# A change to a kernel

A Trainium2 kernel in Tile. Each change is traced through the code before it is run; then its result is given, and at the end why.

## The inputs

From the reference program:

~~~python
D_MODEL = 1024
BATCH = 1
SEQ = 256
DEPTH = 2
GRID_W = 64
CTX_LEN = 256
HEAD_DIM = 64
EPS = 1e-6
NEG = -1e30
N_MOD = 6
SCALE = HEAD_DIM ** -0.5
ROPE_HALF = HEAD_DIM // 2
ROPE_AXIS_FREQS = ROPE_HALF // 2
ROPE_THETA = 10000.0
SWA_Q_HEADS = 8
SWA_KV_HEADS = 2
SWA_GROUP = SWA_Q_HEADS // SWA_KV_HEADS
WINDOW = 128
BLOCK = 128
SWA_WIDTH = SWA_Q_HEADS * HEAD_DIM
SWA_KV_WIDTH = SWA_KV_HEADS * HEAD_DIM
DIFF_HEADS = 4
DIFF_V_DIM = 2 * HEAD_DIM
DIFF_QK_WIDTH = DIFF_HEADS * 2 * HEAD_DIM
DIFF_WIDTH = DIFF_HEADS * DIFF_V_DIM
ATTN_IN = SWA_WIDTH + 2 * SWA_KV_WIDTH + 2 * DIFF_QK_WIDTH + DIFF_WIDTH
POOL_WINDOWS = (2, 4, 8, 16)
POOL_GROUPS = 4
POOL_WIDTH = D_MODEL // 2
POOL_GDIM = POOL_WIDTH // POOL_GROUPS
LRU_WIDTH = D_MODEL // 2
LRU_BLOCKS = 8
LRU_BDIM = LRU_WIDTH // LRU_BLOCKS
CONV_W = 4
CONV_LEFT = CONV_W // 2
LRU_C = 8.0
REC_IN = POOL_WIDTH + 2 * LRU_WIDTH
MIX_WIDTH = SWA_WIDTH + DIFF_WIDTH
PEER_HEADS = 8
PEER_NKEYS = 128
PEER_QDIM = 256
~~~

The reference program's inputs, by name, type and shape:

~~~text
x: float32 [1, 256, 1024]
c: float32 [1, 1024]
ctx: float32 [1, 256, 1024]
c_ctx: float32 [1024]
w_mod: float32 [2, 1024, 6144]
b_mod: float32 [2, 6144]
norm_mix: float32 [2, 1024]
norm_ffn: float32 [2, 1024]
w_out: float32 [2, 1024, 1024]
attn_w_in: float32 [1, 1024, 2304]
swa_sink: float32 [1, 8]
diff_lambda: float32 [1, 4, 64]
diff_subln: float32 [1, 128]
rec_w_in: float32 [1, 1024, 1536]
pool_w: float32 [1, 4, 128, 128]
pool_scale: float32 [1, 512]
lru_conv_w: float32 [1, 4, 512]
lru_conv_b: float32 [1, 512]
lru_wa: float32 [1, 2, 8, 64, 64]
lru_ba: float32 [1, 2, 512]
lru_wx: float32 [1, 2, 8, 64, 64]
lru_bx: float32 [1, 2, 512]
lru_lambda: float32 [1, 2, 512]
peer_wq: float32 [2, 1024, 2048]
peer_subkeys: float32 [2, 8, 2, 128, 128]
peer_u: float32 [2, 16384, 1024]
peer_v: float32 [2, 16384, 1024]
final_norm: float32 [1024]
~~~

## The kernel

This version passes the check below. Parts that the changes do not touch are left out, as marked.

~~~python
import math
from contextlib import ExitStack
import concourse.bass as bass
import concourse.tile as tile
from concourse import mybir
F32 = mybir.dt.float32
F32R = mybir.dt.float32r
BF16 = mybir.dt.bfloat16
F16 = mybir.dt.float16
I32 = mybir.dt.int32
U32 = mybir.dt.uint32
AF = mybir.ActivationFunctionType
OP = mybir.AluOpType
AX = mybir.AxisListType
PSUM = bass.MemoryType.PSUM
DRAM = bass.MemoryType.DRAM
D = 1024
P = 128
C = D // P
LC = 256
LL = 256
T = LC + LL
EPS = 1e-6
HD = 64
SC = HD ** -0.5
LAM0 = 0.8 - 0.6 * math.exp(0.0)
NK = 128
TOPK = 16
HEADS = 8
JB = 8
TG = 16
WSC = 2.0 ** 14
PACE = 1.04
XU = 20
KT = 3
NPQ = 8
NPB = 20
NQL = 3
NBL = 6
LOW = -3.0e38
POOLW = (2, 4, 8, 16)
class Trunk:
    def __init__(self, tc, a):
        self.tc, self.nc, self.a = tc, tc.nc, a
        self.es = ExitStack()
    def pool(self, es, name, bufs=1, space=None, **kw):
        if space is not None:
            kw["space"] = space
        return es.enter_context(self.tc.tile_pool(name=name, bufs=bufs, **kw))
    def setup(self):
# ... lines 51 to 53 left out
        self.hp = self.pool(self.es, "acts")
        self.sm = self.pool(self.es, "small", 2)
        self.dram = self.pool(self.es, "scratch", 1, DRAM)
        self.ct = k.tile([P, C, 2], F32, name="ct")
        nc.sync.dma_start(self.ct, a["ccT"])
        self.XT = k.tile([P, C, T], F32, name="XT")
        nc.scalar.activation(self.ct, self.ct, AF.Silu)
        self.bm = k.tile([P, 2, 48], F32, name="bm")
        nc.gpsimd.dma_start(self.bm, a["bmod"])
        self.nw = k.tile([P, 5, C], F32, name="nw")
        nc.gpsimd.dma_start(self.nw, a["norms"])
        it = k.tile([P, P], F32, name="it")
        nc.gpsimd.iota(it, pattern=[[1, P]], base=0, channel_multiplier=-1,
                       allow_small_or_imprecise_dtypes=True)
        self.ident = k.tile([P, P], F32, name="ident")
        nc.vector.tensor_scalar(self.ident, it, 0.0, None, op0=OP.is_equal)
        self.iota = k.tile([P, P], F32, name="iota")
        nc.gpsimd.iota(self.iota, pattern=[[1, P]], base=0, channel_multiplier=0,
                       allow_small_or_imprecise_dtypes=True)
        self.iota16 = k.tile([P, P], F16, name="iota16")
        nc.vector.tensor_copy(self.iota16, self.iota)
        self.ones1 = k.tile([P, 1], F32, name="ones1")
        nc.vector.memset(self.ones1, 1.0)
        self.mv = [k.tile([P, 48, 2], F32, name=f"mv{l}") for l in range(2)]
    def mod_dots(self, l, n, ss=(0, 1)):
        nc = self.nc
        r = self.mp.tile([P, D], F32, tag="wm", name="wm", bufs=2)
        nc.sync.dma_start(r, self.a["wmodT"][l, n])
        for s in ss:
            j = self.mp.tile([P, D], F32, tag="modjunk", name="mj", bufs=1)
            nc.vector.scalar_tensor_tensor(j, r, 1.0, self.cb[:, s], op0=OP.mult, op1=OP.mult,
                                           accum_out=self.mv[l][:, n, s:s + 1])
    def mod_first(self, ps):
        nc = self.nc
        acc = [ps.tile([P, 2, T], F32, tag="S", name=f"macc{i}") for i in range(2)]
        for c in range(C):
            for x in range(2):
                r = self.w.tile([P, D], F32, tag="raw", name="wm0", bufs=4)
# ... lines 92 to 98 left out
    def mod_pool(self, es, l):
        nc = self.nc
        self.mp = self.pool(es, f"modp{l}", side="right")
        self.cb = self.mp.tile([P, 2, D], F32, name="cb")
        nc.sync.dma_start(self.cb, bass.AP(tensor=self.a["cc"].tensor, offset=self.a["cc"].offset,
                                           ap=[[0, P], [1, 2 * D]]))
        nc.scalar.activation(self.cb, self.cb, AF.Silu)
    def mod_first_fin(self, ps):
        nc, acc = self.nc, self.macc
        row = self.hp.tile([2, 4, T], F32, tag="hl", name="mrow")
        for x in range(2):
            for y in range(2):
                if y:
                    nc.vector.tensor_copy(row[:, x * 2 + y], acc[x][:2, y])
                else:
                    nc.scalar.activation(row[:, x * 2 + y], acc[x][:2, y], AF.Copy)
        pt = ps.tile([P, 16, 2], F32, tag="sm", name="pmt")
        for n in range(16):
            nc.tensor.transpose(pt[:, n], row[:, n // 4, (n % 4) * P:(n % 4 + 1) * P], self.ident[:2, :2])
        nc.vector.tensor_copy(self.mv[0][:, :16], pt)
        for m in range(2):
            self.mod_fin(0, m)
    def mod_fin(self, l, m, ss=(0, 1)):
        nc = self.nc
        v = self.mv[l][:, m * 8:m * 8 + 8, ss[0]:ss[-1] + 1]
        b = self.bm[:, l, m * 8:m * 8 + 8][:, :, None].to_broadcast([P, 8, len(ss)])
        nc.vector.tensor_tensor(v, v, b, op=OP.add)
        if m in (1, 4):
            w = self.nw[:, (l if m == 1 else 2 + l)][:, :, None].to_broadcast([P, 8, len(ss)])
            nc.vector.tensor_scalar(v, v, 1.0, None, op0=OP.add)
            nc.vector.tensor_tensor(v, v, w, op=OP.mult)
    def mvec(self, l, m, c, s):
        return self.mv[l][:, m * 8 + c, s:s + 1]
    def rsqrt(self, y, x):
        V = self.nc.vector
        V.tensor_scalar(y.bitcast(I32), x.bitcast(I32), -0.5, 1597463007.0, op0=OP.mult, op1=OP.add)
        t = self.sm.tile(list(y.shape), F32, tag="rt", name="rt")
        for _ in range(3):
            V.tensor_tensor(t, y, y, op=OP.mult)
            V.scalar_tensor_tensor(t, t, -0.5, x, op0=OP.mult, op1=OP.mult)
            V.scalar_tensor_tensor(y, t, 1.5, y, op0=OP.add, op1=OP.mult)
    def sq_acc(self, tot, c, t0, t1, eng=None):
        nc, n = self.nc, t1 - t0
        sq = tot if c == 0 else self.tp.tile([P, LL], F32, tag="tot", name="sq", bufs=4)[:, :n]
        nc.scalar.activation(sq, self.XT[:, c, t0:t1], AF.Square)
        if c:
            (eng or nc.vector).tensor_tensor(tot, tot, sq, op=OP.add)
    def new_tot(self):
        return self.tp.tile([P, LL], F32, tag="tot", name="tot", bufs=4)
    def norm_rs(self, pq, tot, start=True):
        nc, n = self.nc, tot.shape[-1]
        nt = n // P
        for i in range(nt):
            nc.tensor.matmul(pq[:, i:i + 1], tot[:, i * P:(i + 1) * P], self.ones1, start=start, stop=True,
                             skip_group_check=not start)
        ms = self.sm.tile([P, nt], F32, tag="ms", name="ms")
        nc.vector.tensor_scalar(ms, pq, 1.0 / D, EPS, op0=OP.mult, op1=OP.add)
        rs = self.sm.tile([P, nt], F32, tag="rs", name="rs")
        self.rsqrt(rs, ms)
        return rs
    def norm_rb(self, np_, pb, rs, start=True):
        nc, nt = self.nc, rs.shape[-1]
        for i in range(nt):
            nc.tensor.matmul(pb[:, i * P:(i + 1) * P], rs[:, i:i + 1].to_broadcast([P, P]), self.ident,
                             start=start, stop=True, skip_group_check=not start)
        rb = np_.tile([P, nt * P], F32, tag="rb", name="rb")
        nc.vector.tensor_copy(rb, pb)
        return rb
    def norm_bcast(self, ps, np_, t0, t1, tot=None):
        nc, n = self.nc, t1 - t0
        if tot is None:
            tot = np_.tile([P, n], F32, tag="tot", name="tot")
            for c in range(C):
                sq = tot if c == 0 else np_.tile([P, n], F32, tag="hy", name="sq", bufs=3)
                nc.scalar.activation(sq, self.XT[:, c, t0:t1], AF.Square)
                if c:
                    nc.vector.tensor_tensor(tot, tot, sq, op=OP.add)
        rs = self.norm_rs(ps.tile([P, n // P], F32, tag="sm", name="pq"), tot)
        return self.norm_rb(np_, ps.tile([P, n], F32, tag="mm", name="pb"), rs)
    def h_tiles(self):
        return (self.hp.tile([P, C, T], F32R, tag="hh", name="hh"),
                self.hp.tile([P, C, T], F32R, tag="hl", name="hl"))
    def make_h(self, ps, l, half, t0, t1, out=None, o0=0, mid=None, tot=None):
        nc, n = self.nc, t1 - t0
        with ExitStack() as es:
            np_ = self.pool(es, f"norm{l}{half}{t0}")
            rb = self.norm_bcast(ps, np_, t0, t1, tot)
            if mid:
                mid()
            h = out or self.h_tiles()
            for c in range(C):
                self.h_chunk(np_, l, half, c, h, rb, t0, t1, o0)
        return tuple(x[:, :, o0:o0 + n] for x in h)
    def h_chunk(self, np_, l, half, c, h, rb, t0, t1, o0, dve=(2, 5)):
        nc, n = self.nc, t1 - t0
        hh, hl = (x[:, c, o0:o0 + n] for x in h)
        y = np_.tile([P, n], F32, tag="hy", name="hy", bufs=3)
# ... lines 196 to 201 left out
        if dve:
            nc.vector.tensor_copy(hh, y)
        else:
            nc.scalar.activation(hh, y, AF.Copy)
        (nc.vector if c in dve else nc.gpsimd).tensor_tensor(hl, y, hh.bitcast(F32), op=OP.subtract)
    def split(self, hi, lo, x):
        self.nc.scalar.activation(hi, x, AF.Copy)
        self.nc.vector.tensor_tensor(lo, x, hi.bitcast(F32), op=OP.subtract)
    def load_split(self, src, lo_engine=None, hi_dve=False):
        nc = self.nc
        r = self.w.tile([P, D], F32, tag="raw", name="wr", bufs=4)
        nc.sync.dma_start(r, src)
        hi = self.w.tile([P, D], F32R, tag="whi", name="whi", bufs=3)
        lo = self.w.tile([P, D], F32R, tag="wlo", name="wlo", bufs=3)
        if hi_dve:
            nc.vector.tensor_copy(hi, r)
        else:
            nc.scalar.activation(hi, r, AF.Copy)
        (lo_engine or nc.vector).tensor_tensor(lo, r, hi.bitcast(F32), op=OP.subtract)
        return hi, lo
    def mm3(self, out, w, h, t0, t1, cs=range(C)):
        nc = self.nc
        (whi, wlo), (hh, hl) = w, h
        for c in cs:
            s = slice(c * P, (c + 1) * P)
            nc.tensor.matmul(out, whi[:, s], hh[:, c, t0:t1], start=c == 0, stop=False)
            nc.tensor.matmul(out, whi[:, s], hl[:, c, t0:t1], start=False, stop=False)
            nc.tensor.matmul(out, wlo[:, s], hh[:, c, t0:t1], start=False, stop=c == C - 1)
    def w_out(self, ps, l, mix, t0, t1):
        nc, n = self.nc, t1 - t0
        for d in range(C):
            w = self.load_split(self.a["w_out"][l, d])
            p = ps.tile([P, n], F32, tag="mm", name="po")
            self.mm3(p, w, mix, 0, n)
            for s in range(2):
                u0, u1 = max(t0, s * LC), min(t1, (s + 1) * LC)
                if u0 < u1:
                    x = self.XT[:, d, u0:u1]
                    nc.vector.scalar_tensor_tensor(x, p[:, u0 - t0:u1 - t0], self.mvec(l, 2, d, s), x,
                                                   op0=OP.mult, op1=OP.add)
    def attention(self):
        nc, a = self.nc, self.a
        with ExitStack() as es:
            ps = self.pool(es, "psA", 2, PSUM)
            self.mod_first(ps)
            h = self.make_h(ps, 0, 0, 0, T, mid=lambda: self.mod_first_fin(ps))
            ap = self.pool(es, "attn")
            cos = ap.tile([P, LL], F32, name="cos")
            sin = ap.tile([P, LL], F32, name="sin")
            msk = ap.tile([P, 2, P], BF16, name="msk")
            ib = ap.tile([P, P], BF16, name="ib")
            nc.vector.tensor_copy(ib, self.ident)
            nc.gpsimd.dma_start(cos, a["cos"])
            nc.gpsimd.dma_start(sin, a["sin"])
            nc.gpsimd.dma_start(msk, a["mask"])
            sink = ap.tile([P, 8], F32, name="sink")
            nc.gpsimd.dma_start(sink, bass.AP(tensor=a["sink"].tensor, offset=a["sink"].offset,
                                            ap=[[0, P], [1, 8]]))
            sub = ap.tile([P, P], F32, name="sub")
            nc.gpsimd.dma_start(sub, bass.AP(tensor=a["subln"].tensor, offset=a["subln"].offset,
                                           ap=[[0, P], [1, P]]))
            with ExitStack() as es2:
                wk = self.pool(es2, "projw", 2)
                self.mod_pool(es2, 0)
                lv = self.mp.tile([P, 4, HD], F32, name="lv")
                nc.gpsimd.dma_start(lv, bass.AP(tensor=a["dlam"].tensor, offset=a["dlam"].offset,
                                                ap=[[0, P], [1, 4 * HD]]))
                self.project(ps, ap, wk, h, cos, sin)
                e2 = ap.tile([P, 2], F32, name="e2")
                for i in range(2):
                    j = wk.tile([P, HD], F32, tag="lj", name="lj")
                    nc.vector.scalar_tensor_tensor(j, lv[:, 2 * i], 1.0, lv[:, 2 * i + 1], op0=OP.mult,
                                                           op1=OP.mult, accum_out=e2[:, i:i + 1])
                nc.scalar.activation(e2, e2, AF.Exp)
                nlam = ap.tile([P, 1], F32, name="nlam")
                nc.vector.tensor_tensor(nlam, e2[:, 1:2], e2[:, 0:1], op=OP.subtract)
                nc.vector.tensor_scalar(nlam, nlam, -LAM0, None, op0=OP.add)
                nc.vector.tensor_scalar(sub, sub, 1.0 - LAM0, None, op0=OP.mult)
            for m in range(2, 5):
                self.mod_fin(0, m)
            self.hf = self.h_tiles()
            mix = tuple(x[:, :, LC:] for x in self.hf)
            cst = (sink, msk, ib, sub, nlam)
            wk = self.pool(es, "attw", 2)
            for _ in self.att_seg(ps, wk, 0, mix, cst):
                pass
            self.w_out(ps, 0, mix, 0, LC)
            hc = self.make_h(ps, 0, 1, 0, LC, self.hf)
            f = self.u_fill(ps, hc)
            for _ in self.att_seg(ps, wk, 1, mix, cst):
                next(f, None)
            self.w_out(ps, 0, mix, LC, T)
            for _ in f:
                pass
            self.make_h(ps, 0, 1, LC, T, self.hf, LC)
    def u_step(self, ps, l, j, h, t0, t1, raw=False):
        nc, n = self.nc, t1 - t0
        w = self.load_split(self.a["uT"][l, j], nc.gpsimd, raw)
        p = ps.tile([P, n], F32, tag="mm", name="pu")
        self.mm3(p, w, h, t0, t1)
        g = self.w.tile([P, T], F32, tag="gel", name="gel", bufs=3)[:, :n]
        nc.scalar.activation(g, p, AF.Copy if raw else AF.Gelu)
        nc.scalar.dma_start(self.Gd[l][j][:, t0:t1], g)
    def u_fill(self, ps, h):
        for j in range(XU):
            self.u_step(ps, 0, j, h, 0, LC, True)
            yield
    def project(self, ps, ap, wk, h, cos, sin):
        nc, a = self.nc, self.a
        qk = []
        vt = ap.tile([P, 4, 4, P], F32, name="vt")
        vh = ap.tile([P, 4, 4, HD], F32R, name="vh")
        vl = ap.tile([P, 4, 4, HD], F32R, name="vl")
        for x in (vh, vl):
            nc.gpsimd.memset(x.bitcast(F32), 0.0)
        rest = [(0, n) for n in range(16, 40)]
        for nt in range(18):
            w = self.load_split(a["w_in"][nt], nc.gpsimd)
            p = ps.tile([P, T], F32, tag="mm", name="pp")
            self.mm3(p, w, h, 0, T)
            if nt < 13:
                hi = ap.tile([P, T], F32R, name=f"qh{nt}")
                lo = ap.tile([P, T], F32R, name=f"ql{nt}")
                qk.append((hi, lo))
                self.split(hi[:, :LC], lo[:, :LC], p[:, :LC])
                sw = wk.tile([P, LL], F32, tag="sw", name="sw")
                for b in range(4):
                    nc.scalar.activation(sw[b * 32:(b + 1) * 32],
                                         p[(b ^ 1) * 32:(b ^ 1) * 32 + 32, LC:], AF.Copy)
                nc.vector.tensor_tensor(sw, sw, sin, op=OP.mult)
                o = wk.tile([P, LL], F32, tag="ro", name="ro")
                nc.vector.tensor_tensor(o, p[:, LC:], cos, op=OP.mult)
                nc.vector.tensor_tensor(o, o, sw, op=OP.add)
                nc.vector.tensor_copy(hi[:, LC:], o)
                nc.gpsimd.tensor_tensor(lo[:, LC:], o, hi[:, LC:].bitcast(F32), op=OP.subtract)
            else:
                o = wk.tile([P, T], F32, tag="vT", name="vT")
                nc.scalar.activation(o, p, AF.Copy)
                pt = ps.tile([P, 4, P], F32, tag="sm", name="ptv")
                for b in range(4):
                    nc.tensor.transpose(pt[:, b], o[:, b * P:(b + 1) * P], self.ident)
                if nt == 13:
                    self.split(vh[:, :, 0::3], vl[:, :, 0::3], pt.rearrange("p b (i e) -> p b i e", i=2))
                else:
                    nc.vector.tensor_copy(vt[:, :, nt - 14], pt)
            for _ in range(2):
                if rest:
                    self.mod_dots(*rest.pop(0))
        self.vt, self.vs, self.qk = vt, (vh, vl), qk
    def scores(self, ps, tt, pr, nk, cst):
        nc, qk, swa = self.nc, self.qk, pr < 4
        t = slice(tt * P, (tt + 1) * P)
        (qh, ql), (kh, kl) = (qk[pr], qk[4]) if swa else (qk[pr + 1], qk[pr + 5])
        mask = swa and tt >= 2
        S = ps.tile([P, 2, T], F32, tag="S", name="S")[:, :, :nk]
        for n, (x, y) in enumerate(((qh, kh), (qh, kl), (ql, kh))):
            for i in range(2):
                r = slice(i * HD, i * HD + HD)
                nc.tensor.matmul(S[:, i], x[r, t], y[r, :nk], start=n == 0, stop=n == 2 and not mask)
        if mask:
            mb = 3 if tt == 2 else 2
            for i in range(2):
                nc.tensor.matmul(S[:, i, mb * P:(mb + 1) * P], cst[2], cst[1][:, tt - 2], start=False, stop=True)
        return S
    def softmax(self, wk, S, pr, nk, cst):
        nc, swa = self.nc, pr < 4
        mx = wk.tile([P, 2], F32, tag="mx", name="mx", bufs=4)
        nc.vector.tensor_reduce(mx, S, axis=AX.X, op=OP.max)
        if swa:
            sk = cst[0][:, pr:pr + 5:4]
            nc.vector.scalar_tensor_tensor(mx, mx, SC, sk, op0=OP.mult, op1=OP.max)
            nc.vector.tensor_scalar(mx, mx, -1.0, None, op0=OP.mult)
        else:
            nc.vector.tensor_scalar(mx, mx, -SC, None, op0=OP.mult)
        E = wk.tile([P, 2, T], F32, tag="E", name="E")[:, :, :nk]
        sume = wk.tile([P, 2], F32, tag="sume", name="sume", bufs=4)
        for i in range(2):
            nc.scalar.activation(E[:, i], S[:, i], AF.Exp, bias=mx[:, i:i + 1], scale=SC,
                                 accum_out=sume[:, i:i + 1])
        if swa:
            se = wk.tile([P, 2], F32, tag="se", name="se", bufs=4)
            nc.vector.tensor_tensor(se, sk, mx, op=OP.add)
            nc.scalar.activation(se, se, AF.Exp)
            nc.vector.tensor_tensor(sume, sume, se, op=OP.add)
        nc.vector.reciprocal(sume, sume)
        if not swa:
            nc.vector.tensor_tensor(sume[:, 1:2], sume[:, 1:2], cst[4], op=OP.mult)
        nc.vector.tensor_scalar(E[:, 0], E[:, 0], sume[:, 0:1], None, op0=OP.mult)
        if swa:
            nc.vector.tensor_scalar(E[:, 1], E[:, 1], sume[:, 1:2], None, op0=OP.mult)
        else:
            nc.vector.scalar_tensor_tensor(E[:, 0], E[:, 1], sume[:, 1:2], E[:, 0], op0=OP.mult, op1=OP.add)
        return E
    def att_seg(self, ps, wk, seg, mix, cst):
        nc = self.nc
        mh, ml = mix
        nk = LC * (seg + 1)
        nb = nk // P
        vh, vl = self.vs
        def transp(E, i):
            pt = ps.tile([P, 4, P], F32, tag="sm", name="pt")[:, :nb]
            for b in range(nb):
                nc.tensor.transpose(pt[:, b], E[:, i, b * P:(b + 1) * P], self.ident)
            return pt
        for pr in range(4):
            hi = [wk.tile([P, 4, LC], F32R, tag="PTh", name=f"PTh{i}")[:, :nb] for i in range(2)]
            lo = [wk.tile([P, 4, LC], F32R, tag="PTl", name=f"PTl{i}")[:, :nb] for i in range(2)]
            for x in range(2):
                E = self.softmax(wk, self.scores(ps, seg * 2 + x, pr, nk, cst), pr, nk, cst)
                for i in range(2):
                    to = slice(x * P, (x + 1) * P)
                    self.split(hi[i][:, :, to], lo[i][:, :, to], transp(E, i))
                yield
            po = ps.tile([P, LC], F32, tag="mm", name="poT")
            for i in range(2):
                for b in range(nb):
                    first, last = i + b == 0, i + b == nb
                    x, y = vh[:, b, 2 * i:2 * i + 2], vl[:, b, 2 * i:2 * i + 2]
                    nc.tensor.matmul(po, x, hi[i][:, b], start=first, stop=False)
                    nc.tensor.matmul(po, x, lo[i][:, b], start=False, stop=False)
                    nc.tensor.matmul(po, y, hi[i][:, b], start=False, stop=last)
            self.split(mh[:, pr], ml[:, pr], po)
        dn = [wk.tile([P, 4, P], F32, tag="dn", name=f"dn{x}") for x in range(2)]
        ssq = wk.tile([P, 2, 4], F32, tag="ssq", name="ssq")
        for pr in range(4):
            for x in range(2):
                E = self.softmax(wk, self.scores(ps, seg * 2 + x, pr + 4, nk, cst), pr + 4, nk, cst)
                pt = transp(E, 0)
                PT = wk.tile([P, 4, P], F32, tag="PT", name="PT")[:, :nb]
                nc.scalar.activation(PT, pt, AF.Copy)
                pd = ps.tile([P, P], F32, tag="mm", name="pd")
                for b in range(nb):
                    nc.tensor.matmul(pd, PT[:, b], self.vt[:, b, pr], start=b == 0, stop=b == nb - 1)
                nc.scalar.activation(dn[x][:, pr], pd, AF.Copy)
                sj = wk.tile([P, P], F32, tag="sj", name="sj")
                nc.vector.scalar_tensor_tensor(sj, dn[x][:, pr], 1.0, dn[x][:, pr], op0=OP.mult,
                                               op1=OP.mult, accum_out=ssq[:, x, pr:pr + 1])
                yield
        V = nc.vector
        V.tensor_scalar(ssq, ssq, 1.0 / P, EPS, op0=OP.mult, op1=OP.add)
        rs = wk.tile([P, 2, 4], F32, tag="drs", name="drs")
        self.rsqrt(rs, ssq)
        for x in range(2):
            for i in range(4):
                V.scalar_tensor_tensor(dn[x][:, i], dn[x][:, i], rs[:, x, i:i + 1], cst[3], op0=OP.mult, op1=OP.mult)
            pt = ps.tile([P, 4, P], F32, tag="sm", name="ptd")
            for i in range(4):
                nc.tensor.transpose(pt[:, i], dn[x][:, i], self.ident)
            to = slice(x * P, (x + 1) * P)
            self.split(mh[:, 4:8, to], ml[:, 4:8, to], pt)
    def routing(self, l, ps, rp, qpool, h, n, Wd):
        nc, a = self.nc, self.a
        nt = n // P
        sk = rp.tile([P, 16, NK], F32, name="skey")
        nc.sync.dma_start(sk, a["skeys"][l])
        st = [rp.tile([P, 16, NK], F32, name=f"st{i}") for i in range(nt)]
        for hp in range(16):
            w = self.load_split(a["wq"][l, hp])
            p = ps.tile([P, n], F32, tag="mm", name="pq")
            self.mm3(p, w, h, 0, n)
            qT = rp.tile([P, n], F32, tag="qT", name="qT", bufs=2)
            nc.scalar.activation(qT, p, AF.Copy)
            s = ps.tile([P, nt, NK], F32, tag="sm", name="pscore")
            for i in range(nt):
                nc.tensor.matmul(s[:, i], qT[:, i * P:(i + 1) * P], sk[:, hp], start=True, stop=True)
            for i in range(nt):
                if i % 2:
                    nc.scalar.activation(st[i][:, hp], s[:, i], AF.Copy)
                else:
                    nc.vector.tensor_copy(st[i][:, hp], s[:, i])
        yield
        for i in range(nt):
            yield from self.route_tile(l, ps, rp, st[i], i, Wd)
    def route_tile(self, l, ps, rp, s, it, Wd):
        nc = self.nc
        V = nc.vector
        sv = rp.tile([P, 16, TOPK], F32, tag="sv", name="sv")
        si = rp.tile([P, 16, TOPK], U32, tag="si", name="si")
        for hp in range(16):
# ... lines 481 to 484 left out
            V.max_index(si[:, hp, 8:], sv[:, hp, 8:], s[:, hp])
            yield 1.05
        cand = rp.tile([P, HEADS, TOPK, TOPK], F32, tag="cand", name="cand")
        svp = sv.rearrange("p (h x) k -> p h x k", x=2)
        V.tensor_tensor(cand, svp[:, :, 0, :, None].to_broadcast([P, HEADS, TOPK, TOPK]),
                        svp[:, :, 1, None, :].to_broadcast([P, HEADS, TOPK, TOPK]), op=OP.add)
        yield 2.2
        tv = rp.tile([P, HEADS, TOPK], F32, tag="tv", name="tv")
        ti = rp.tile([P, HEADS, TOPK], U32, tag="ti", name="ti")
        for hh in range(HEADS):
# ... lines 495 to 499 left out
            V.max_index(ti[:, hh, 8:], tv[:, hh, 8:], cd)
            yield 1.7
        sif = rp.tile([P, 16, TOPK], F32, tag="sif", name="sif")
        V.tensor_copy(sif, si)
        sifp = sif.rearrange("p (h x) k -> p h x k", x=2)
        ab = rp.tile([P, 2, HEADS, TOPK], U32, tag="ab", name="ab")
        V.tensor_single_scalar(ab[:, 0], ti, 4, op=OP.logical_shift_right)
        V.tensor_single_scalar(ab[:, 1], ti, 15, op=OP.bitwise_and)
        abf = rp.tile([P, 2, HEADS, TOPK], F32, tag="abf", name="abf")
        V.tensor_copy(abf, ab)
        g = rp.tile([P, 3, HEADS, TOPK], F32, tag="g", name="g")
        for x in range(2):
            eq = rp.tile([P, HEADS, TOPK, TOPK], F32, tag="cand", name="eq")
            V.tensor_tensor(eq.rearrange("p h k j -> p (h k) j"),
                            abf[:, x].rearrange("p h k -> p (h k)")[:, :, None].to_broadcast([P, P, TOPK]),
                            self.iota[:, None, :TOPK].to_broadcast([P, P, TOPK]), op=OP.is_equal)
            yield 2.2
            V.tensor_tensor(eq, eq, sifp[:, :, x, None, :].to_broadcast([P, HEADS, TOPK, TOPK]), op=OP.mult)
            yield 2.2
            V.tensor_reduce(g[:, x], eq, axis=AX.X, op=OP.add)
            yield 2.2
        e = g[:, 2]
        V.tensor_tensor(e, tv, tv[:, :, 0:1].to_broadcast([P, HEADS, TOPK]), op=OP.subtract)
        nc.scalar.activation(e, e, AF.Exp)
        z = rp.tile([P, HEADS], F32, tag="z", name="z")
# ... lines 525 to 528 left out
        pt = ps.tile([P, 3, P], F32, tag="sm", name="ptr")
        for x in range(3):
            nc.tensor.transpose(pt[:, x], g[:, x].rearrange("p h k -> p (h k)"), self.ident)
        gT = rp.tile([P, 4, P], F32, tag="gT", name="gT")
        V.tensor_copy(gT[:, :3], pt)
        c16 = rp.tile([P, P], F16, tag="c16", name="c16")
        V.tensor_copy(c16, gT[:, 2])
        V.tensor_tensor(gT[:, 3], gT[:, 2], c16, op=OP.subtract)
        V.tensor_copy(gT[:, 2], c16)
        yield 2.2
        HB = 4
        lag = []
        def flush(x):
            stg, A, B, u0, t0 = x
            for q0 in range(u0, u0 + HB, 4):
                pw = ps.tile([P, 4, P], F32, tag="pw", name="pw")
                for t in range(q0, q0 + 4):
                    for y in range(2):
                        nc.tensor.matmul(pw[:, t - q0], A[:, t - u0], B[:, y, t - u0], start=y == 0, stop=y == 1)
                nc.scalar.activation(stg[:, :, q0 - t0:q0 - t0 + 4], pw.rearrange("p t j -> p j t"),
                                     AF.Copy, scale=1.0 / WSC)
            if u0 + HB == t0 + TG:
                nc.gpsimd.dma_start(Wd[it * (P // TG) + t0 // TG], stg)
        for t0 in range(0, P, TG):
            stg = rp.tile([P, NK, TG], F32, tag="stg", name="stg", bufs=2)
            for u0 in range(t0, t0 + TG, HB):
                A = rp.tile([P, HB, P], F16, tag="A", name="A", bufs=4)
                B = rp.tile([P, 2, HB, P], F16, tag="B", name="B", bufs=4)
                V.tensor_tensor(A, self.iota[:, None, :].to_broadcast([P, HB, P]),
                                gT[:, 0, u0:u0 + HB, None].to_broadcast([P, HB, P]), op=OP.is_equal)
                for t in range(u0, u0 + HB):
# ... lines 560 to 562 left out
                    if t % 4 == 3:
                        yield 2.3
                lag.append((stg, A, B, u0, t0))
                if len(lag) > 2:
                    flush(lag.pop(0))
        for x in lag:
            yield 0.1
            flush(x)
    def peer(self, l, t0, extra=None):
        nc, a = self.nc, self.a
        n = T - t0
        Wd = self.dram.tile([n // TG, P, NK, TG], F32, name=f"Wd{l}")
        Gd = self.Gd[l]
        with ExitStack() as es:
            ps = self.pool(es, f"psU{l}", 2, PSUM)
            h = self.make_h(ps, l, 1, t0, T, tot=self.tot) if l else self.hf
            rp = self.pool(es, f"route{l}")
            r = self.routing(l, ps, rp, None, h, n, Wd)
            next(r)
            es.enter_context(self.tc.manual_schedule(engines={mybir.EngineType.PE}))
            total = (n // P) * 134.0
            done = 0.0
            pe, pet = 0.0, NK - (XU / 2 if l == 0 else 0)
            for j in range(NK):
                self.u_step(ps, l, j, h, LC if l == 0 and j < XU else 0, n)
                pe += 0.5 if l == 0 and j < XU else 1.0
                while done * pet < total * pe * PACE:
                    c = next(r, None)
                    if c is None:
                        break
                    done += c
            for _ in r:
                pass
        es = ExitStack()
        if l == 0:
            self.rec_consts()
            self.nx = self.pool(self.res, "normx")
        ps = self.pool(es, f"psV{l}", 1, PSUM)
# ... lines 601 to 605 left out
        y = [ps.tile([P, n], F32, name=f"y{d}") for d in range(C)]
        last = []
        for j in range(NK):
            if j % JB == 0:
                wb = vp.tile([P, n // TG, JB, TG], F32, tag="wb", name="wb")
                nc.sync.dma_start(wb, Wd[:, :, j:j + JB, :].rearrange("g i j t -> i g j t"))
            g = vp.tile([P, n], F32, tag="gr", name="gr", bufs=3)
            nc.sync.dma_start(g, Gd[j])
            if l == 0 and j < XU:
                nc.scalar.activation(g[:, :LC], g[:, :LC], AF.Gelu)
            w = self.load_split(a["vT"][l, j])
            G = vp.tile([P, n], F32, tag="G", name="G")
            nc.vector.tensor_tensor(G.rearrange("p (g t) -> p g t", t=TG), wb[:, :, j % JB, :],
                                    g.rearrange("p (g t) -> p g t", t=TG), op=OP.mult)
            gh = vp.tile([P, n], F32R, tag="gh", name="gh", bufs=3)
            gl = vp.tile([P, n], F32R, tag="gl", name="gl", bufs=3)
            self.split(gh, gl, G)
            v = (w, gh, gl)
            if j < NK - KT:
                for d in range(C):
                    self.v_mm(y[d], v, d, 0, n, j == 0)
            else:
                last.append(v)
            if extra:
                next(extra, None)
        if extra:
            for _ in extra:
                pass
        if l == 0:
            self.bridge(es, y, last)
        else:
            self.tot = self.new_tot()
            for d in range(C):
# ... lines 639 to 643 left out
    def v_extra(self, extra, me):
        yield from extra
        me.close()
        self.wx = ExitStack()
        wx = self.pool(self.wx, "wx", side="right")
        self.rec_src()
        for n in range(3):
            self.raw_load(n)
            yield
        for n in range(3):
            self.raw_split(n, self.nc.scalar, self.nc.gpsimd, wx)
            yield
    def v_mm(self, y, v, d, n0, n1, first=False):
        nc = self.nc
        (hi, lo), gh, gl = v
        s = slice(d * P, (d + 1) * P)
        for x, w, g in ((0, hi, gh), (1, hi, gl), (2, lo, gh)):
            nc.tensor.matmul(y[:, n0:n1], w[:, s], g[:, n0:n1], start=first and x == 0, stop=False,
                             skip_group_check=True)
    def v_add(self, l, y, d, s, y0):
        x = self.XT[:, d, s * LC:(s + 1) * LC]
        self.nc.vector.scalar_tensor_tensor(x, y[:, y0:y0 + LC], self.mvec(l, 5, d, s), x, op0=OP.mult, op1=OP.add)
    def bridge(self, es, y, last):
# ... lines 667 to 682 left out
        totl = self.new_tot()
        for k, (v, d) in enumerate(seq):
            if k == NPQ:
                rs = self.norm_rs(pq, tot, False)
# ... lines 687 to 696 left out
    def mod_rest(self):
        for n in range(40, 48):
            self.mod_dots(0, n)
            yield
        self.mod_fin(0, 5)
        for n in range(48):
            self.mod_dots(1, n, (0, 1) if n < 16 else (1,))
            yield
        for m in range(6):
            self.mod_fin(1, m, (0, 1) if m < 2 else (1,))
    def rec_consts(self):
        nc, a, V = self.nc, self.a, self.nc.vector
# ... lines 709 to 711 left out
        for nm, shape, src in (("cw", [P, 4, 5], "conv"), ("gb", [P, 2, 2, 4], "lrub"), ("lam", [P, 8], "lrul"),
                               ("pw", [P, 4, P], "poolw"), ("psc", [P, 4], "pools"), ("rc", [P, 4, LL], "rcnt")):
            k[nm] = rp.tile(shape, F32, name=nm)
            nc.sync.dma_start(k[nm], a[src])
        gh = k["gh"] = rp.tile([P, 2, 2, 4, P], F32R, name="gwh")
        gl = k["gl"] = rp.tile([P, 2, 2, 4, P], F32R, name="gwl")
        for d in range(2):
            for g in range(2):
                gw = self.w.tile([P, 4, P], F32, tag="gel", name="gw", bufs=3)
                nc.sync.dma_start(gw, a["lruw"][:, d, g])
                self.split(gh[:, d, g], gl[:, d, g], gw)
        lam = k["lam"]
        z = rp.tile([P, 8], F32, name="lz")
        nc.scalar.activation(z, lam, AF.Abs)
        nc.scalar.activation(z, z, AF.Exp, scale=-1.0)
        q = rp.tile([P, 8], F32, name="lq")
# ... lines 728 to 731 left out
        s = rp.tile([P, 8], F32, name="ls")
# ... lines 733 to 739 left out
        for nm, m in (("sp", 8.0), ("nsp", -8.0)):
            k[nm] = rp.tile([P, 8], F32, name=nm)
            V.tensor_scalar(k[nm], s, m, None, op0=OP.mult)
    def rec_src(self):
        a, H = self.a, D // 2
        self.src = ([a["rw_in"][n] for n in (4, 5, 6, 7, 0, 1, 2, 3, 8, 9, 10, 11)]
                    + [a["w_out"][1, d, :, x * H:(x + 1) * H] for x in range(2) for d in range(C)])
        self.raws, self.ws = {}, {}
    def recurrent(self, h, tot):
        with ExitStack() as es:
            ps = self.pool(es, "psR", 2, PSUM)
            rp = self.pool(es, "rec")
            wk = self.pool(es, "recw", 2)
            self.rec_body(ps, rp, wk, h, tot)
    def raw_load(self, n):
        src = self.src[n]
        r = self.raws[n] = self.w.tile([P, D], F32, tag="raw", name="wr", bufs=4)[:, :src.shape[-1]]
        self.nc.sync.dma_start(r, src)
    def raw_split(self, n, he, le, pool=None):
        nc, r = self.nc, self.raws.pop(n)
        m = r.shape[-1]
        hi, lo = ((pool or self.w).tile([P, D], F32R, tag=f"w{x}{n if pool else ''}", name=f"w{x}",
                                        bufs=1 if pool else 3)[:, :m] for x in ("hi", "lo"))
        if he is nc.scalar:
            he.activation(hi, r, AF.Copy)
        else:
            he.tensor_copy(hi, r)
        le.tensor_tensor(lo, r, hi.bitcast(F32), op=OP.subtract)
        self.ws[n] = (hi, lo)
    def rec_body(self, ps, rp, wk, h, tot):
        nc, a, k = self.nc, self.a, self.rk
        V, G, A = nc.vector, nc.gpsimd, nc.scalar
        R = rp.tile([P, 2, 4, T], F32, name="R")
        I = rp.tile([P, 2, 4, T], F32, name="I")
        pc, us, uhl, dds = {}, {}, {}, {}
        engines = {**{3: (A, G), 4: (A, V), 5: (A, V), 6: (A, V), 7: (A, V), 8: (V, G), 9: (V, G), 10: (V, G), 11: (V, G)}, **{n: (V, V if n%2 else G) for n in range(20,28)}}
        def nxt(n):
            if n + 3 < len(self.src):
                self.raw_load(n + 3)
            if n < len(self.src):
                self.raw_split(n, *engines.get(n, (V, G)))
        def conv_mm(ii, t0, t1, cs=range(C)):
            for c in cs:
                for i in ii:
                    if i not in pc:
                        pc[i] = ps.tile([P, T], F32, tag=("mm", "mm", "acc2", "acc3")[i], name="pr", bufs=2 - i // 2)
                    self.mm3(pc[i][:, t0:t1], self.ws[i], h, t0, t1, (c,))
        def conv(i):
            p = pc.pop(i)
            del self.ws[i]
            u = us[i] = wk.tile([P, T], F32, tag="u", name="u")
# ... lines 791 to 796 left out
            uh = wk.tile([P, T], F32R, tag="uh", name="uh")
            ul = wk.tile([P, T], F32R, tag="ul", name="ul")
# ... lines 799 to 801 left out
        def gates(i):
            u = us.pop(i)
            uh, ul = uhl.pop(i)
            for gi, o in ((0, R), (1, I)):
                for d in range(2):
                    p = ps.tile([P, T], F32, tag="sm", name="pg")
# ... lines 808 to 816 left out
        def pool(i):
            p = ps.tile([P, LL], F32, tag="mm", name="pr2")
            self.mm3(p, self.ws.pop(4 + i), h, LC, T)
            xp = wk.tile([P, LL + 16], F32, tag="xp", name="xp")
            G.memset(xp[:, :8], 0.0)
            G.memset(xp[:, LL + 8:], 0.0)
            A.activation(xp[:, 8:8 + LL], p, AF.Copy)
            W = POOLW[i]
            src, ln = xp, LL + 16
            x = 1
            while x < W:
                o = wk.tile([P, LL + 16], F32, tag="pl", name="pl", bufs=2)
                ln -= x
                G.tensor_tensor(o[:, :ln], src[:, :ln], src[:, x:x + ln], op=OP.add)
                src, x = o, 2 * x
            dd = dds[i] = wk.tile([P, LL], F32, tag="dd", name="dd")
            G.tensor_tensor(dd, src[:, 8 - W // 2:8 - W // 2 + LL], k["rc"][:, i], op=OP.mult)
            G.tensor_tensor(dd, dd, xp[:, 8:8 + LL], op=OP.subtract)
        def pool_out(i):
            p2 = ps.tile([P, LL], F32, tag="sm", name="pp2")
            nc.tensor.matmul(p2, k["pw"][:, i], dds.pop(i), start=True, stop=True)
            yo = wk.tile([P, LL], F32, tag="yo", name="yo", bufs=1)
            A.activation(yo, p2, AF.Copy, scale=k["psc"][:, i:i + 1])
            A.activation(pm[:, 0, i], yo, AF.Copy)
            V.tensor_tensor(pm[:, 1, i], yo, pm[:, 0, i].bitcast(F32), op=OP.subtract)
        def gate_branch(i):
            p = ps.tile([P, LL], F32, tag="mm", name="pr3")
            self.mm3(p, self.ws.pop(8 + i), h, LC, T)
            A.activation(gg[:, i], p, AF.Gelu)
        def decay(i):
            for d in range(2):
                x = d * 4 + i
                a_ = R[:, d, i]
                A.activation(a_, a_, AF.Exp, scale=k["nsp"][:, x:x + 1])
                a2 = self.w.tile([P, T], F32, tag="gel", name="a2", bufs=3)
                V.tensor_tensor(a2, a_, a_, op=OP.mult)
                V.scalar_tensor_tensor(TH[:, d, i], a2, 1.0, TH[:, d, i], op0=OP.add, op1=OP.mult)
        def root(i):
            for d in range(2):
                A.activation(TH[:, d, i], TH[:, d, i], AF.Sqrt)
        def scan(i):
            for d in range(2):
                V.tensor_tensor(I[:, d, i], I[:, d, i], TH[:, d, i], op=OP.mult)
            V.tensor_tensor_scan(I[:, 0, i], R[:, 0, i], I[:, 0, i], 0.0, op0=OP.mult, op1=OP.add)
            b, a_ = I[:, 1, i], R[:, 1, i]
            V.tensor_tensor_scan(b[:, LC - 1::-1], a_[:, LC - 1::-1], b[:, LC - 1::-1], 0.0, op0=OP.mult, op1=OP.add)
            V.tensor_tensor_scan(b[:, :LC - 1:-1], a_[:, :LC - 1:-1], b[:, :LC - 1:-1], b[:, 0:1],
                                 op0=OP.mult, op1=OP.add)
            V.tensor_tensor(I[:, 0, i, LC:], I[:, 0, i, LC:], I[:, 1, i, LC:], op=OP.add)
        xs = (0, 1, 2)
        conv_mm(xs, 0, LC, range(NQL))
        rs = self.norm_rs(ps.tile([P, LL // P], F32, tag="acc0", name="pq", bufs=1), tot)
        conv_mm(xs, 0, LC, range(NQL, NBL))
        rb = self.norm_rb(self.nx, ps.tile([P, LL], F32, tag="acc1", name="pb", bufs=1), rs)
# ... lines 871 to 881 left out
        TH = rp.tile([P, 2, 4, T], F32, tag="TH", name="TH")
        pm = rp.tile([P, 2, 4, LL], F32R, name="pmix")
        gg = rp.tile([P, 4, LL], F32, name="gg")
# ... lines 885 to 919 left out
        acc = [ps.tile([P, 2, LL], F32, tag=f"acc{i}", name=f"acc{i}", bufs=1) for i in range(4)]
        pmx = (pm[:, 0], pm[:, 1])
        for d in range(C):
            self.w_half(acc, 0, d, pmx)
            nxt(16 + d)
            if d == 2:
                rm = rp.tile([P, 2, 4, LL], F32R, tag="TH", name="rmix")
# ... lines 927 to 937 left out
        self.rs.close()
    def w_half(self, acc, half, d, mix):
        nc = self.nc
        mh, ml = mix
        hi, lo = self.ws.pop(12 + half * C + d)
        o = acc[d % 4][:, d // 4]
        for c in range(4):
            s = slice(c * P, (c + 1) * P)
            first = half == 0 and c == 0 and d < 4
            last = half == 1 and c == 3
            nc.tensor.matmul(o, hi[:, s], mh[:, c], start=first, stop=False, skip_group_check=True)
            nc.tensor.matmul(o, hi[:, s], ml[:, c], start=False, stop=False, skip_group_check=True)
            nc.tensor.matmul(o, lo[:, s], mh[:, c], start=False, stop=last, skip_group_check=True)
    def final(self):
        nc = self.nc
        with ExitStack() as es:
            ps = self.pool(es, "psF", 2, PSUM)
            fp = self.pool(es, "fin", 2)
            pb = self.norm_bcast(ps, fp, LC, T, self.tot)
            for c in range(C):
                o = fp.tile([P, LL], F32, tag="fo", name="fo")
                nc.vector.scalar_tensor_tensor(o, pb, self.nw[:, 4, c:c + 1], self.XT[:, c, LC:],
                                               op0=OP.mult, op1=OP.mult)
                nc.sync.dma_start(self.a["out"][c * P:(c + 1) * P], o)
    def run(self):
        self.setup()
        self.Gd = [self.dram.tile([NK, P, T - l * LC], F32, name=f"Gd{l}") for l in range(2)]
        self.attention()
        self.tp = self.pool(self.es, "tots")
        self.peer(0, 0, self.mod_rest())
        self.wx.close()
        self.res.close()
        self.peer(1, LC)
        self.final()
        self.es.close()
def _layout(i):
# ... lines 974 to 976 left out
    def blocks(w):
        k, n = w.shape[-2:]
        lead = w.shape[:-2]
        w = w.reshape(lead + (k // P, P, n // P, P))
        m = len(lead)
        return w.transpose(tuple(range(m)) + (m + 2, m + 1, m, m + 3)).reshape(lead + (n // P, P, k))
    def chunks(v):
        v = v.reshape(v.shape[:-1] + (v.shape[-1] // P, P))
        return np.moveaxis(v, -1, 0)
# ... lines 986 to 1023 left out
    col = np.tile(np.arange(64), rows).astype(np.float32)
# ... lines 1025 to 1035 left out
def _build(nc, shapes):
    a = {n: nc.dram_tensor(f"in_{n}", s, dt, kind="ExternalInput").ap() for n, (s, dt) in shapes.items()}
    a["out"] = nc.dram_tensor("out_0_dram", (D, LL), F32, kind="ExternalOutput").ap()
    with tile.TileContext(nc) as tc:
        Trunk(tc, a).run()
def kernel(**inputs):
    import numpy as np
    import concourse.bacc as bacc
    from concourse.bass_utils import run_bass_kernel_spmd
    lay = _layout(inputs)
    nc = bacc.Bacc("TRN2", target_bir_lowering=False, num_devices=1)
    _build(nc, {n: (v.shape, mybir.dt.from_np(v.dtype)) for n, v in lay.items()})
    r = run_bass_kernel_spmd(nc, [{f"in_{n}": v for n, v in lay.items()}], core_ids=[0])
    got = np.asarray(r.results[0]["out_0_dram"])
    return np.ascontiguousarray(got.T).reshape(1, LL, D)
~~~

## The check

Each version is built for the chip and then run in the instruction-level simulator with its race detector on. The run must end, and the outputs must be finite and agree with the reference within bounds. A version can fail by a data race, a semaphore race, a deadlock, NaN or inf, wrong values, a read of memory that it has not written, or a refusal by the build. The simulator fills memory that was never written with NaN and refuses most reads of bytes that still belong to an earlier tile. Tile gives a tile its slot at its first write; tiles of one tag take their slots in the order in which the code first writes them, while other ready work may be reordered; a deadlock over slots is found when the kernel is built.

## Change 1, to the kernel above

~~~diff
--- before.py
+++ after.py
@@ -239,6 +239,7 @@
                     x = self.XT[:, d, u0:u1]
                     nc.vector.scalar_tensor_tensor(x, p[:, u0 - t0:u1 - t0], self.mvec(l, 2, d, s), x,
                                                    op0=OP.mult, op1=OP.add)
+            yield
     def attention(self):
         nc, a = self.nc, self.a
         with ExitStack() as es:
@@ -266,7 +267,9 @@
                 lv = self.mp.tile([P, 4, HD], F32, name="lv")
                 nc.gpsimd.dma_start(lv, bass.AP(tensor=a["dlam"].tensor, offset=a["dlam"].offset,
                                                 ap=[[0, P], [1, 4 * HD]]))
-                self.project(ps, ap, wk, h, cos, sin)
+                wc = self.pool(es2, "attc", 2)
+                oc = [self.w.tile([P, 2, LC], F32, tag="gel", name="oc", bufs=3) for _ in range(2)]
+                self.project(ps, ap, wk, h, cos, sin, lambda: self.att_swa(ps, wc, 0, oc, (sink, msk, ib)))
                 e2 = ap.tile([P, 2], F32, name="e2")
                 for i in range(2):
                     j = wk.tile([P, HD], F32, tag="lj", name="lj")
@@ -280,20 +283,27 @@
             for m in range(2, 5):
                 self.mod_fin(0, m)
             self.hf = self.h_tiles()
-            mix = tuple(x[:, :, LC:] for x in self.hf)
+            mixc, mixl = (tuple(x[:, :, t:t + LC] for x in self.hf) for t in (0, LC))
             cst = (sink, msk, ib, sub, nlam)
             wk = self.pool(es, "attw", 2)
-            for _ in self.att_seg(ps, wk, 0, mix, cst):
+            for i in range(2):
+                self.split(mixc[0][:, 2 * i:2 * i + 2], mixc[1][:, 2 * i:2 * i + 2], oc[i])
+            dc = self.att_diff(ps, wk, 0, mixc, cst)
+            self.weave(self.att_swa(ps, wk, 1, mixl, cst), dc)
+            for _ in dc:
                 pass
-            self.w_out(ps, 0, mix, 0, LC)
+            dl = self.att_diff(ps, wk, 1, mixl, cst)
+            self.weave(self.w_out(ps, 0, mixc, 0, LC), dl)
             hc = self.make_h(ps, 0, 1, 0, LC, self.hf)
             f = self.u_fill(ps, hc)
-            for _ in self.att_seg(ps, wk, 1, mix, cst):
-                next(f, None)
-            self.w_out(ps, 0, mix, LC, T)
+            self.weave(dl, f)
+            self.weave(self.w_out(ps, 0, mixl, LC, T), f)
             for _ in f:
                 pass
             self.make_h(ps, 0, 1, LC, T, self.hf, LC)
+    def weave(self, first, second):
+        for _ in first:
+            next(second, None)
     def u_step(self, ps, l, j, h, t0, t1, raw=False):
         nc, n = self.nc, t1 - t0
         w = self.load_split(self.a["uT"][l, j], nc.gpsimd, raw)
@@ -306,23 +316,25 @@
         for j in range(XU):
             self.u_step(ps, 0, j, h, 0, LC, True)
             yield
-    def project(self, ps, ap, wk, h, cos, sin):
+    def project(self, ps, ap, wk, h, cos, sin, fill):
         nc, a = self.nc, self.a
-        qk = []
+        qk = self.qk = {}
         vt = ap.tile([P, 4, 4, P], F32, name="vt")
         vh = ap.tile([P, 4, 4, HD], F32R, name="vh")
         vl = ap.tile([P, 4, 4, HD], F32R, name="vl")
         for x in (vh, vl):
             nc.gpsimd.memset(x.bitcast(F32), 0.0)
         rest = [(0, n) for n in range(16, 40)]
-        for nt in range(18):
+        self.vt, self.vs = vt, (vh, vl)
+        f = None
+        for k, nt in enumerate((0, 1, 2, 3, 4, 13, 5, 9, 14, 6, 10, 15, 7, 11, 16, 8, 12, 17)):
             w = self.load_split(a["w_in"][nt], nc.gpsimd)
             p = ps.tile([P, T], F32, tag="mm", name="pp")
             self.mm3(p, w, h, 0, T)
             if nt < 13:
                 hi = ap.tile([P, T], F32R, name=f"qh{nt}")
                 lo = ap.tile([P, T], F32R, name=f"ql{nt}")
-                qk.append((hi, lo))
+                qk[nt] = hi, lo
                 self.split(hi[:, :LC], lo[:, :LC], p[:, :LC])
                 sw = wk.tile([P, LL], F32, tag="sw", name="sw")
                 for b in range(4):
@@ -335,7 +347,7 @@
                 nc.vector.tensor_copy(hi[:, LC:], o)
                 nc.gpsimd.tensor_tensor(lo[:, LC:], o, hi[:, LC:].bitcast(F32), op=OP.subtract)
             else:
-                o = wk.tile([P, T], F32, tag="vT", name="vT")
+                o = self.w.tile([P, T], F32, tag="gel", name="vT", bufs=3)
                 nc.scalar.activation(o, p, AF.Copy)
                 pt = ps.tile([P, 4, P], F32, tag="sm", name="ptv")
                 for b in range(4):
@@ -347,7 +359,12 @@
             for _ in range(2):
                 if rest:
                     self.mod_dots(*rest.pop(0))
-        self.vt, self.vs, self.qk = vt, (vh, vl), qk
+            if k == 6:
+                f = fill()
+            if f and k % 3:
+                next(f, None)
+        for _ in f:
+            pass
     def scores(self, ps, tt, pr, nk, cst):
         nc, qk, swa = self.nc, self.qk, pr < 4
         t = slice(tt * P, (tt + 1) * P)
@@ -373,7 +390,7 @@
             nc.vector.tensor_scalar(mx, mx, -1.0, None, op0=OP.mult)
         else:
             nc.vector.tensor_scalar(mx, mx, -SC, None, op0=OP.mult)
-        E = wk.tile([P, 2, T], F32, tag="E", name="E")[:, :, :nk]
+        E = wk.tile([P, 2, nk if swa else T], F32, tag="E", name="E")[:, :, :nk]
         sume = wk.tile([P, 2], F32, tag="sume", name="sume", bufs=4)
         for i in range(2):
             nc.scalar.activation(E[:, i], S[:, i], AF.Exp, bias=mx[:, i:i + 1], scale=SC,
@@ -392,25 +409,24 @@
         else:
             nc.vector.scalar_tensor_tensor(E[:, 0], E[:, 1], sume[:, 1:2], E[:, 0], op0=OP.mult, op1=OP.add)
         return E
-    def att_seg(self, ps, wk, seg, mix, cst):
-        nc = self.nc
-        mh, ml = mix
+    def transp(self, ps, E, i, nb):
+        pt = ps.tile([P, 4, P], F32, tag="sm", name="pt")[:, :nb]
+        for b in range(nb):
+            self.nc.tensor.transpose(pt[:, b], E[:, i, b * P:(b + 1) * P], self.ident)
+        return pt
+    def att_swa(self, ps, wk, seg, mix, cst):
+        nc = self.nc
         nk = LC * (seg + 1)
         nb = nk // P
         vh, vl = self.vs
-        def transp(E, i):
-            pt = ps.tile([P, 4, P], F32, tag="sm", name="pt")[:, :nb]
-            for b in range(nb):
-                nc.tensor.transpose(pt[:, b], E[:, i, b * P:(b + 1) * P], self.ident)
-            return pt
         for pr in range(4):
-            hi = [wk.tile([P, 4, LC], F32R, tag="PTh", name=f"PTh{i}")[:, :nb] for i in range(2)]
-            lo = [wk.tile([P, 4, LC], F32R, tag="PTl", name=f"PTl{i}")[:, :nb] for i in range(2)]
+            hi = [wk.tile([P, nb, LC], F32R, tag="PTh", name=f"PTh{i}") for i in range(2)]
+            lo = [wk.tile([P, nb, LC], F32R, tag="PTl", name=f"PTl{i}") for i in range(2)]
             for x in range(2):
                 E = self.softmax(wk, self.scores(ps, seg * 2 + x, pr, nk, cst), pr, nk, cst)
                 for i in range(2):
                     to = slice(x * P, (x + 1) * P)
-                    self.split(hi[i][:, :, to], lo[i][:, :, to], transp(E, i))
+                    self.split(hi[i][:, :, to], lo[i][:, :, to], self.transp(ps, E, i, nb))
                 yield
             po = ps.tile([P, LC], F32, tag="mm", name="poT")
             for i in range(2):
@@ -420,13 +436,21 @@
                     nc.tensor.matmul(po, x, hi[i][:, b], start=first, stop=False)
                     nc.tensor.matmul(po, x, lo[i][:, b], start=False, stop=False)
                     nc.tensor.matmul(po, y, hi[i][:, b], start=False, stop=last)
-            self.split(mh[:, pr], ml[:, pr], po)
+            if seg:
+                self.split(mix[0][:, pr], mix[1][:, pr], po)
+            else:
+                nc.scalar.activation(mix[pr // 2][:, pr % 2], po, AF.Copy)
+    def att_diff(self, ps, wk, seg, mix, cst):
+        nc = self.nc
+        mh, ml = mix
+        nk = LC * (seg + 1)
+        nb = nk // P
         dn = [wk.tile([P, 4, P], F32, tag="dn", name=f"dn{x}") for x in range(2)]
         ssq = wk.tile([P, 2, 4], F32, tag="ssq", name="ssq")
         for pr in range(4):
             for x in range(2):
                 E = self.softmax(wk, self.scores(ps, seg * 2 + x, pr + 4, nk, cst), pr + 4, nk, cst)
-                pt = transp(E, 0)
+                pt = self.transp(ps, E, 0, nb)
                 PT = wk.tile([P, 4, P], F32, tag="PT", name="PT")[:, :nb]
                 nc.scalar.activation(PT, pt, AF.Copy)
                 pd = ps.tile([P, P], F32, tag="mm", name="pd")
~~~

### Trace

1. The diff, hunk by hunk.
   - `w_out` becomes a generator with one `yield` per `d`.
   - `attention`, in `es2`: new pool `attc` (2 bufs), two `oc` tiles on tag `gel` of `self.w`, and a callback passed to `project`.
   - `attention`, afterwards: `oc` is split into `mixc`; `att_swa`, `att_diff`, `w_out` and `u_fill` are woven.
   - `project`: `qk` becomes a dict, the `nt` order changes, `vT` moves to tag `gel`, and the callback is advanced.
   - `softmax`: `E` has width `nk` for swa.
   - `att_seg` becomes `att_swa` and `att_diff`; `PTh`/`PTl` have width `nb`; segment 0 writes `oc` through a Copy.
   - Partly left out: `setup`, `mod_first`, `h_chunk`; nothing is guessed about those lines.

2. `w_out`. Is any caller left that only calls it? Both printed uses, `self.weave(self.w_out(ps, 0, mixc, 0, LC), dl)` and the one with `mixl`, iterate it to its end. The `yield` sits in the `d` loop, so there are 8 yields, and XT chunk `d` is already updated at each.

3. Names at the first read. `lambda: self.att_swa(ps, wc, 0, oc, (sink, msk, ib))` keeps indices 0, 1 and 2 of `cst`. Segment 0 has `tt` 0 and 1, so `mask` is false and indices 1 and 2 go unread; `cst[4]` is read only when not swa. `sink` is loaded by the DMA above.

4. Order inside `project`. The sequence is 0,1,2,3,4,13,5,9,14,6,10,15,7,11,16,8,12,17: every value 0..17 once. `fill()` comes at k=6. The nexts fall at k=7,8,10,11,13,14,16,17, eight of them. At k=7 the generator first runs `scores(ps, 0, 0, 256, cst)`, reading `qk[0]` and `qk[4]`, both written by k=4. `vh`/`vl` are split at `nt == 13`, k=5, and read at the third next. `self.vs` is set before the loop. The eighth next stops after pr=3, x=1; `for _ in f` then runs the last `po`. `att_diff` reads `qk[pr+1]` (5..8) and `qk[pr+5]` (9..12), the same keys as the old list, after the loop.

5. Can tag `gel` (3 slots) deadlock? First writes in code order:
   - vT13 at k=5 and vT14 at k=8.
   - `oc[0]` at k=10, when the third next runs the first `po`.
   - vT15 at k=11 and vT16 at k=14.
   - `oc[1]` at k=16, when the seventh next finishes pr=2.
   - vT17 at k=17.

   Each vT is freed by its own four transposes, which need only a `sm` bank. At k=17 the two `oc` tiles hold two slots and vT17 takes the third, after vT16 was freed. The `oc` tiles are freed by `self.split(mixc[0][:, 2 * i:2 * i + 2], ..., oc[i])`, ahead of the first `u_step` that writes a `gel` tile. No vT waits for an `oc` tile to be freed. `[P, 2, LC]` and `[P, T]` are both 2048 bytes.

6. Coverage of `oc`: `mix[pr // 2][:, pr % 2]` gives (0,0), (0,1), (1,0), (1,1); all bytes are written before the split. Copy from PSUM to fp32 SBUF is a legal ScalarE access. The later split yields the same hi/lo pair from the same fp32 values. Holding it in `oc` is needed, since `hh`/`hl` have one buffer and still carry `h`. `self.hf` is first written at the `oc` splits, after `project` issued all readers of `h`; Tile waits for those matmuls, none of which needs `hf`.

7. SBUF during `project`, in bytes per partition, with the printed tiles:
   - constants 19584; `self.w` 47104 (raw 16384, whi 12288, wlo 12288, gel 6144); `hh`/`hl` 32768; small 192.
   - `attn`: 3360 + 16384 for vt/vh/vl + 53248 for 26 q tiles + 64 = 73056.
   - `projw` without vT: 4608. `modp0`: 8192 + 4096 + 8192 + 1024 = 21504.
   - `attc`: E 4096, PTh 4096, PTl 4096, three small tags 384 = 12672.

   Total 211488. The Trainium skill's SBUF page gives about 208 KiB usable: about 1,300 bytes remain.

8. Does unseen text disturb that margin? The attention phase of the old kernel gives a comparison: 19584 + 47104 + 32768 + 192 + 73056 = 172704, plus `attw` 34304 (E, PTh, PTl 8192 each, dn 4096, PT 4096, sj 1024, small 512), plus the `norm` pool of `make_h(ps, 0, 1, 0, LC, ...)` at 5120, equals 212128. That printed sum was already placed on top of the same long-lived pools, and is 640 above the new peak. In the new version `attw` keeps those sizes: `att_swa` runs there only with `nk` = 512 and `nb` = 4, and `att_diff` asks `E` for `T`. The allocation therefore fits.

9. PSUM. `mm` has 2 banks, `sm` 2, `S` 2×2, eight in all, unchanged. Inside one `next`, each `S`, `pt` and `po` is written and consumed; the `p` and `ptv` of `project` are drained before the next is called. Tile orders two engines on one bank of one tile. Could the interleaving open two accumulation groups in one bank? No `mm` group spans a yield. The halves of `S` sit in separate 2 KiB banks.

10. Shapes in `att_swa`, segment 0: `hi[i][:, :, to]` is [P,2,128] and `pt` is cut to `[:, :2]`, equal shapes. `i + b == nb` is met only at i=1, b=1, so `stop` falls on the last matmul. In segment 1 it is i=1, b=3.

11. Slots held across yields in `attw`. `att_swa` holds PTh and PTl, two each; `att_diff` holds two `dn` and one `ssq`. These tags are not shared between them. The shared `E`, `mx` and `sume` are used up within a step. `weave` advances `dc` eight times; `for _ in dc: pass` runs its tail. Then `dl` takes `dn` after the tail's transposes release the old pair.

12. Does each reader of `hf` follow its writer? `mixc` chunks 0..3 come from the `oc` splits and 4..7 from the `dc` tail, both before `w_out(..., mixc, ...)`. That loop makes eight nexts of `dl`, consuming its eight yields but leaving its tail. `make_h` overwrites columns 0..255, after `w_out` read them. `self.weave(dl, f)` runs the tail, which writes `mixl` chunks 4..7, before `w_out(..., mixl, ...)` reads them; chunks 0..3 came from `att_swa`. `f` gets no step there, then 8 in the last weave, and `for _ in f` runs the other 12: all 20 of `XU` reach `Gd`.

13. Pool lifetimes: `wc` closes with `es2` after `project` has exhausted `f`; `dc` and `dl` use the later `attw`. `e2` and `nlam` are ready before `dc` starts. `mod_fin(0, m)` for m in 2..4 precedes `w_out` and `make_h`.

14. Weighing. No race, missing writer, illegal operand or cyclic slot wait was found. The riskiest new access is `oc` in `gel` beside `vT`, closed by the `oc` split standing before the first `u_step`; the tightest quantity is the 211488-byte peak, below the 212128 of step 8. The forecast is that the version passes.

Verdict before the run: it passes the check (chance of passing: 88 in 100).

### Result

The version passed the check.

## Why change 1 passed

A near version read memory that it had not written, or went out of bounds:

~~~text
RuntimeError: Attempt to read data for sbuf tensor hh_1614 (id: 304) accessed memory that's potentially conflicting with
  - hh_243 (line 179, 
~~~

From that version to this one:

~~~diff
--- before.py
+++ after.py
@@ -289,5 +289,8 @@
             for i in range(2):
                 self.split(mixc[0][:, 2 * i:2 * i + 2], mixc[1][:, 2 * i:2 * i + 2], oc[i])
-            self.weave(self.att_swa(ps, wk, 1, mixl, cst), self.att_diff(ps, wk, 0, mixc, cst))
+            dc = self.att_diff(ps, wk, 0, mixc, cst)
+            self.weave(self.att_swa(ps, wk, 1, mixl, cst), dc)
+            for _ in dc:
+                pass
             dl = self.att_diff(ps, wk, 1, mixl, cst)
             self.weave(self.w_out(ps, 0, mixc, 0, LC), dl)
~~~

The change could most easily have broken at the tail of `att_diff`. After its eighth yield it still has to run `rsqrt`, the `ptd` transposes and `self.split(mh[:, 4:8, to], ml[:, 4:8, to], pt)`. `weave` does one `next(second, None)` per yield of `first`. `att_swa` yields 4 × 2 = 8 times, so `dc` stops at its own eighth yield with `mixc` chunks 4..7 unwritten. `for _ in dc: pass` then runs the tail, before `w_out(ps, 0, mixc, 0, LC)` reads all eight chunks through `mm3`.

The near version passed `att_diff` straight into `weave` and dropped it, so that tail never ran. Its message says that `hh_1614` was read where bytes still belong to `hh_243`. Tag `hh` has one buffer, so likely these are `self.hf` and the first `h`. The message names neither the reading instruction nor the columns; likely it is a `w_out` matmul on chunks 4..7.

The deciding rule comes from the code: a generator advanced once per yield does not run what follows its last yield. The refusal of another tile's bytes is the checker's rule. `dl` needs no such loop, because `self.weave(dl, f)` iterates it to its end. Nothing was run on a chip.

The trace in hindsight. The forecast was right. Steps 11 and 12 decided it: `for _ in dc: pass` "runs its tail", and chunks 4..7 come from it before `w_out`. Step 14 named `oc` as the riskiest access, although the near version broke at the `dc` tail.

Step 8 is false in "640 above the new peak", and step 14 in "the tightest quantity is the 211488-byte peak". The new version still opens `attw` and then `norm` in `make_h`, so it too reaches 172704 + 34304 + 5120 = 212128 there, about 700 below about 212,800. 211488 is only the peak in `project`.

The constants term of step 7 rests on the printed part of `setup`. The pass settles the doubts over `gel` slots and SBUF space for this build.

To carry over. When a function with work after its last yield is interleaved by a loop that advances it once per yield of another, count both sets of yields and find the line that runs the tail before its output is read.
